# A change to a kernel

A Trainium2 kernel in raw Bass. Each change is traced through the code before it is run; then its result is given, and at the end why.

## The inputs

From the reference program:

~~~python
D_MODEL = 1024
BATCH = 1
SEQ = 256
DEPTH = 2
GRID_W = 64
CTX_LEN = 256
N_MIXERS = 3
MOD_CHUNKS = 6
NORM_EPS = 1e-6
SGU_CHUNK = 128
SGU_WIDTH = 2 * D_MODEL
SGU_GROUPS = 8
SGU_GROUP_DIM = SGU_WIDTH // SGU_GROUPS
POOL_WINDOWS = (2, 4, 8, 16)
POOL_WIDTH = D_MODEL
POOL_GROUPS = len(POOL_WINDOWS)
POOL_GROUP_DIM = POOL_WIDTH // POOL_GROUPS
HEAD_DIM = 128
N_Q_HEADS = D_MODEL // HEAD_DIM
N_KV_HEADS = 2
Q_PER_KV = N_Q_HEADS // N_KV_HEADS
AXIS_DIM = HEAD_DIM // 2
ROPE_THETA = 10000.0
ATTN_BLOCK = 128
PEER_HEADS = 8
PEER_KEYS = 128
PEER_EXPERTS = PEER_KEYS * PEER_KEYS
PEER_TOPK = 16
PEER_QDIM = 256
PEER_HALF = PEER_QDIM // 2
PEER_CHUNK = 128
kernel_name = 'hybrid_diffusion_sgu_pool_gqa_peer'
_drawn_inputs = setup_inputs
def setup_inputs(seed: int = 0) -> dict:
    key = jax.random.key(seed)
    ks = iter(jax.random.split(key, 32))
    def nrm(shape, scale):
        return jax.random.normal(next(ks), shape, jnp.float32) * scale
    d = D_MODEL
    n_sgu = len(range(0, DEPTH, N_MIXERS))
    n_pool = len(range(1, DEPTH, N_MIXERS))
    n_attn = len(range(2, DEPTH, N_MIXERS))
    qkv_w = (N_Q_HEADS + 2 * N_KV_HEADS) * HEAD_DIM
    return {
        'x': nrm((BATCH, SEQ, d), 1.0),
        'c': nrm((BATCH, d), 1.0),
        'ctx': nrm((BATCH, CTX_LEN, d), 1.0),
        'c_ctx': nrm((d,), 1.0),
        'ada_w': nrm((DEPTH, d, MOD_CHUNKS * d), 0.5 * d ** -0.5),
        'ada_b': nrm((DEPTH, MOD_CHUNKS * d), 0.02),
        'norm1_g': 1.0 + nrm((DEPTH, d), 0.05),
        'norm2_g': 1.0 + nrm((DEPTH, d), 0.05),
        'sgu_w_in': nrm((n_sgu, d, 2 * SGU_WIDTH), d ** -0.5),
        'sgu_v_gain': 1.0 + nrm((n_sgu, SGU_WIDTH), 0.05),
        'sgu_w_s': nrm((n_sgu, SGU_GROUPS, SGU_CHUNK, SGU_CHUNK), SGU_CHUNK ** -0.5),
        'sgu_b_s': 1.0 + nrm((n_sgu, SGU_GROUPS, SGU_CHUNK), 0.05),
        'sgu_w_out': nrm((n_sgu, SGU_WIDTH, d), SGU_WIDTH ** -0.5),
        'pool_w_in': nrm((n_pool, d, POOL_WIDTH), d ** -0.5),
        'pool_w_grp': nrm((n_pool, POOL_GROUPS, POOL_GROUP_DIM, POOL_GROUP_DIM), POOL_GROUP_DIM ** -0.5),
        'pool_scale': 1.0 + nrm((n_pool, POOL_WIDTH), 0.05),
        'pool_w_out': nrm((n_pool, POOL_WIDTH, d), POOL_WIDTH ** -0.5),
        'attn_w_qkv': nrm((n_attn, d, qkv_w), d ** -0.5),
        'attn_q_gain': 1.0 + nrm((n_attn, HEAD_DIM), 0.05),
        'attn_k_gain': 1.0 + nrm((n_attn, HEAD_DIM), 0.05),
        'attn_w_o': nrm((n_attn, N_Q_HEADS * HEAD_DIM, d), (N_Q_HEADS * HEAD_DIM) ** -0.5),
        'peer_w_q': nrm((DEPTH, d, PEER_HEADS * PEER_QDIM), d ** -0.5),
        'peer_k1': nrm((DEPTH, PEER_HEADS, PEER_KEYS, PEER_HALF), PEER_HALF ** -0.5),
        'peer_k2': nrm((DEPTH, PEER_HEADS, PEER_KEYS, PEER_HALF), PEER_HALF ** -0.5),
        'peer_u': nrm((DEPTH, PEER_EXPERTS, d), d ** -0.5),
        'peer_v': nrm((DEPTH, PEER_EXPERTS, d), PEER_HEADS ** -0.5),
        'final_gain': 1.0 + nrm((d,), 0.05),
    }
def setup_inputs(seed=0):
    import zlib
    import numpy as np
    out = dict(_drawn_inputs(seed))
    spreads = {}
    factors = {'norm2_g': 2.966, 'sgu_v_gain': 4.01, 'sgu_b_s': 4.168, 'pool_scale': 4.04}
    for name, (base, spread) in spreads.items():
        noise = np.random.default_rng([zlib.crc32(name.encode()), seed]).standard_normal(out[name].shape)
        drawn = base * np.exp(spread * noise) if base else spread * noise
        out[name] = __import__('jax').numpy.asarray(drawn.astype(out[name].dtype))
    for name, factor in factors.items():
        out[name] = (out[name] * factor).astype(out[name].dtype)
    return out
~~~

## The kernel

This version passes the check below. Parts that the changes do not touch are left out, as marked.

~~~python
from contextlib import ExitStack
import concourse.bass as bass
import numpy as np
from concourse import mybir
P = 128
D = 1024
KT = D // P
T = 256
TT = T // P
LAYERS = 2
CHUNKS = 6
EPS = 1e-6
SGU_W = 2048
SGU_FT = SGU_W // P
SGU_G = 8
HEADS = 8
KEYS = 128
TOPK = 16
HK = HEADS * TOPK
PG = 4
PAD = 8
EXP_TILES = KEYS
RAW = 4
BANKS = 4
HALF = 512
ADA_AT = 32
BAND = KEYS // 2
GRP = 8
NGRP = T // GRP
PAIRS = NGRP // 2
POOL_ORDER = [6, 7, 4, 5, 2, 3, 0, 1]
STREAM = [("w_v", 0, 16), ("w_u", 0, 16), ("w_out", 0, 16), ("w_q", 0, 16), ("u", 0, EXP_TILES), ("v", 0, EXP_TILES),
          ("p_in", 1, 8), ("p_out", 1, 8), ("w_q", 1, 16), ("u", 1, EXP_TILES), ("v", 1, EXP_TILES)]
BASE = {}
TOTAL = 0
for _name, _layer, _tiles in STREAM:
    BASE[_name, _layer] = TOTAL
    TOTAL += _tiles
def build(nc, xt_d, c_d, ada_d, adab_d, n1_d, n2_d, fg_d, w_in_d, vg_d, ws_d, bs_d, w_out_d, p_in_d, p_grp_d,
          ps_d, p_out_d, w_q_d, k1_d, k2_d, u_d, v_d, out_d):
    fp32, f32r, bf16, u32 = mybir.dt.float32, mybir.dt.float32r, mybir.dt.bfloat16, mybir.dt.uint32
    ALU, ACT, AX = mybir.AluOpType, mybir.ActivationFunctionType, mybir.AxisListType
    ds = bass.ds
    stream_dram = {("w_v", 0): w_in_d[SGU_FT:2 * SGU_FT], ("w_u", 0): w_in_d[0:SGU_FT], ("w_out", 0): w_out_d,
                   ("p_in", 1): p_in_d, ("p_out", 1): p_out_d}
    for layer in range(LAYERS):
        stream_dram["w_q", layer] = w_q_d[layer]
        stream_dram["u", layer] = u_d[layer]
        stream_dram["v", layer] = v_d[layer]
    ctx = ExitStack()
    with ctx:
        def sb(name, shape, dt=fp32, at=None):
            return (at or ctx).enter_context(nc.sbuf_tensor(name, shape, dt))
        def sem(name):
            return ctx.enter_context(nc.semaphore(name))
        XT = sb("XT", [P, KT, T])
        raw = [sb(f"raw{s}", [P, KT * P]) for s in range(RAW)]
        wH = [sb(f"wH{s}", [P, HALF], f32r) for s in range(4)]
        wL = [sb(f"wL{s}", [P, HALF], f32r) for s in range(4)]
        hH = sb("hH", [P, KT, T], f32r)
        hL = sb("hL", [P, KT, T], f32r)
        gateH = [sb(f"gateH{x}", [P, T], f32r) for x in range(2)]
        gateL = [sb(f"gateL{x}", [P, T], f32r) for x in range(2)]
        oneB = [sb(f"oneB{x}", [P, KEYS, GRP], bf16) for x in range(2)]
        with ExitStack() as one:
            rstd = sb("rstd", [P, T], at=one)
            std = sb("std", [P, T], at=one)
            sel = sb("sel", [P, 3, TT, HK], at=one)
# ... lines 69 to 74 left out
        iota_g = sb("iota_g", [P, KEYS, GRP], bf16)
        mod = sb("mod", [P, LAYERS * CHUNKS * KT])
        adab = sb("adab", [P, LAYERS * CHUNKS * KT])
        n1 = sb("n1", [P, LAYERS * KT])
        n2 = sb("n2", [P, LAYERS * KT])
# ... lines 80 to 95 left out
        with ExitStack() as mix:
            UV = sb("UV", [P, 32, T], at=mix)
# ... lines 98 to 105 left out
            Z = sb("Z", [P, KT, PAD + T + PAD], at=mix)
# ... lines 107 to 117 left out
        with ExitStack() as tk:
            sb("under_topk", [P, 80 * T], at=tk)
            S = sb("S", [P, TT, 2 * HEADS, KEYS], at=tk)
# ... lines 121 to 124 left out
            C = sb("C", [P, HEADS, TOPK * TOPK], at=tk)
            M = sb("M", [P, HK // 2, TOPK], at=tk)
# ... lines 127 to 131 left out
        with ExitStack() as rr:
            R = sb("R", [P, EXP_TILES, T], at=rr)
# ... lines 134 to 136 left out
        ring = [ctx.enter_context(nc.psum_tensor(f"ring{b}", [P, 512], fp32)) for b in range(BANKS)]
        O = [ctx.enter_context(nc.psum_tensor(f"O{b}", [P, 512], fp32)) for b in range(4)]
# ... lines 139 to 142 left out
        s_const = sem("s_const")
        s_silu = sem("s_silu")
        s_ada = [sem(f"s_ada{x}") for x in range(4)]
        s_acc = sem("s_acc")
        s_acc2 = sem("s_acc2")
        s_modp = sem("s_modp")
        s_mod = sem("s_mod")
        s_raw = [sem(f"s_raw{x}") for x in range(RAW)]
        s_h = sem("s_h")
        s_l0 = sem("s_l0")
        s_l1 = sem("s_l1")
        s_pe = sem("s_pe")
        s_bank_a = sem("s_bank_a")
        s_bank_v = sem("s_bank_v")
        s_res = sem("s_res")
        s_sq = sem("s_sq")
        s_ms = sem("s_ms")
        s_std = sem("s_std")
        s_xn = sem("s_xn")
        s_hf = sem("s_hf")
# ... lines 163 to 195 left out
        def pool_bank(n):
            return O[n % 4]
        def score_bank(b, tt):
            return O[2 * (b % 2) + tt]
        def modcol(layer, chunk, j=0, n=KT):
            at = (layer * CHUNKS + chunk) * KT + j
            return mod[:, at:at + n]
# ... lines 203 to 205 left out
        FIRST, SMALL = 16 * len(first_loads), 16 * len(small_loads)
        NORMS = 2 * LAYERS + 1
        ADA_FRONT, ADA_MLP, ADA_V = 2 * KT, 3 * KT, 7 * KT
        ADA_EARLY = 9
        ADA_SPANS = ((24, 60, 0), (64, 112, 3))
        ADA_SLOTS = tuple(s for s in range(12) if s % 3 < 2)
        W_V, W_U, W_OUT = BASE["w_v", 0], BASE["w_u", 0], BASE["w_out", 0]
        ACT_EVACS = 32
        ACT_PER_LAYER = 16 + EXP_TILES
        @block.sync
        def _(sp):
            def load(src, base, i, s, first=False):
                if not first:
                    sp.wait_ge(s_l0, 4 * i + (base + s - 3))
                    sp.wait_ge(s_l1, 4 * i + (base + s - 3))
                tile = src[s] if first else src[ds(4 * i + s, 1)]
                sp.dma_start(raw[s % RAW][:, :], tile).then_inc(s_raw[s % RAW], 16)
            def load_ada(m, s, first=False):
                if not first:
                    sp.wait_ge(s_acc, m - 3)
                sp.dma_start(ada[s][:, :], ada_d[m] if isinstance(m, int) else ada_d[ds(m, 1)]).then_inc(s_ada[s], 16)
            def load_ada_v(m, s):
                sp.wait_ge(s_acc, m - 3)
                sp.dma_start(ada_v[s][:, :], ada_d[ds(m, 1)]).then_inc(s_ada[s], 16)
            for dst, src in first_loads:
                sp.dma_start(dst, src).then_inc(s_first, 16)
            for s in range(4):
                load_ada(s, s, first=True)
            sp.dma_start(XT[:, :, :], xt_d).then_inc(s_x, 16)
            with sp.Fori(1, ADA_FRONT // 4) as i:
                for s in range(4):
                    load_ada(4 * i + s, s)
            for s in range(RAW):
                load(stream_dram["w_v", 0], 0, 0, s, first=True)
            for s in range(4):
                load_ada(ADA_FRONT + s, s)
            for dst, src in small_loads:
                sp.dma_start(dst, src).then_inc(s_small, 16)
            with sp.Fori(1, 16 // 4) as i:
                for s in range(4):
# ... lines 246 to 251 left out
            with sp.Fori((ADA_MLP - 16) // 4, 16 // 4) as i:
                for s in range(4):
                    load(stream_dram["w_u", 0], W_U, i, s)
            sp.dma_start(keys[:, 0], k1_d[0]).then_inc(s_keys, 16)
            sp.dma_start(keys[:, 1], k2_d[0]).then_inc(s_keys, 16)
            for name, layer, tiles in STREAM[2:]:
                src, base = stream_dram[name, layer], BASE[name, layer]
# ... lines 259 to 273 left out
            for p in range(4):
                sp.wait_ge(s_hf, 4 * (NORMS - 1) + p + 1)
                sp.dma_start(out_d[:, 2 * p:2 * p + 2, :], hf[:, 2 * p:2 * p + 2, :]).then_inc(s_out, 16)
            sp.wait_ge(s_out, 64)
        @block.gpsimd
        def _(pool):
            pool.memset(ident[:, :], 0.0).then_inc(s_const, 1)
            pool.memset(mean_w[:, :], 1.0 / D).then_inc(s_const, 1)
            pool.memset(eps[:, :], EPS).then_inc(s_const, 1)
            pool.memset(ones[:, :], 1.0).then_inc(s_const, 1)
            pool.iota(iota[:, :], [[1, KEYS]], base=0, channel_multiplier=0,
                      allow_small_or_imprecise_dtypes=True).then_inc(s_const, 1)
            pool.wait_ge(s_const, 5)
            pool.affine_select(out=ident[:, :], in_=ident[:, :], compare_op=ALU.not_equal, fill=1.0, base=0,
                               pattern=[[-1, P]], channel_multiplier=1).then_inc(s_const, 1)
            def low_second(base, i, s):
                slot = (2 * s + 1) % 4
                pool.wait_ge(s_h, 8 * i + (2 * (base + s) + 2))
                nc.gpsimd.tensor_tensor(wL[slot][:, :], raw[s % RAW][:, HALF:2 * HALF], wH[slot][:, :].bitcast(fp32),
                                        ALU.subtract).then_inc(s_l1, 1)
            def low_gated(layer, i, s):
                pool.wait_ge(s_gH2, 4 * i + (layer * EXP_TILES + s + 1))
                pool.wait_ge(s_const, 6)
                nc.gpsimd.tensor_tensor(gateL[s % 2][:, :], R[:, ds(4 * i + s, 1), :].rearrange("p a t -> p (a t)"),
                                        gateH[s % 2][:, :].bitcast(fp32), ALU.subtract).then_inc(s_gL2, 1)
            low_second(0, 0, 0)
            low_second(0, 0, 1)
            for layer in range(LAYERS):
                start, v = (0, BASE["p_in", 1])[layer], BASE["v", layer]
                with pool.Fori(start // 4, v // 4) as i:
                    for s in range(4):
                        low_second(0, i, s + 2)
                low_gated(layer, 0, 0)
                low_gated(layer, 0, 1)
                for lo, hi in ((0, 29), (29, 30), (30, 31)):
                    with pool.Fori(lo, hi) as i:
                        for s in range(4):
                            low_gated(layer, i, s + 2)
                            low_second(v, i, s + 2)
                    if layer == 0 and lo == 0:
                        pool.wait_ge(s_acc, ADA_FRONT + ADA_MLP + ADA_V)
                        pool.dma_start(UV[:, 0:8, :], p_grp_d).then_inc(s_late, 16)
                    if layer == 0 and lo == 29:
                        pool.dma_start(keys[:, 0], k1_d[1]).then_inc(s_late, 16)
                        pool.dma_start(keys[:, 1], k2_d[1]).then_inc(s_late, 16)
                for s in range(4):
                    if s < 2:
                        low_gated(layer, 31, s + 2)
                    if layer < LAYERS - 1 or s < 2:
                        low_second(v, 31, s + 2)
        @block.scalar
        def _(act):
            def split_high(base, i, s, halves=(0, 1)):
                for half in halves:
                    q = 8 * i + (2 * (base + s) + half)
                    if half == 0:
                        act.wait_ge(s_raw[s % RAW], 16 * i + (base + s) // 4 * 16 + 16)
                    if not (isinstance(q, int) and q < 4):
                        act.wait_ge(s_pe, q - 3)
                    nc.scalar.activation(wH[(2 * s + half) % 4][:, :], raw[s % RAW][:, half * HALF:half * HALF + HALF],
                                         ACT.Copy).then_inc(s_h, 1)
            def ahead(base, i, s):
                split_high(base, i, s + 2)
            def square(j):
                return nc.scalar.activation(sq[:, j, :], XT[:, j, :], ACT.Square).then_inc(s_sq, 1)
            def root(n):
                act.wait_ge(s_ms, n + 1)
                nc.scalar.activation(std[:, :], O[0][:, 0:T], ACT.Sqrt, bias=eps[:, :]).then_inc(s_std, 1)
            def norm(n):
                if n > 0:
                    root(n)
                else:
                    act.wait_ge(s_mod, 1)
                for p in range(4):
                    act.wait_ge(s_xn, 4 * n + p + 1)
                    for k in (2 * p, 2 * p + 1):
                        if n == NORMS - 1:
                            ins = nc.scalar.activation(hf[:, k, :], sq[:, k, :], ACT.Copy, scale=fg[:, k:k + 1])
                        else:
                            ins = nc.scalar.activation(hf[:, k, :], sq[:, k, :], ACT.Identity,
                                                       bias=modcol(n // 2, 3 * (n % 2), k, 1), scale=gs[:, n, k:k + 1])
                    ins.then_inc(s_hf, 1)
                    if n < NORMS - 1:
                        act.wait_ge(s_hf, 4 * n + p + 1)
                        nc.scalar.activation(hH[:, 2 * p:2 * p + 2, :], hf[:, 2 * p:2 * p + 2, :], ACT.Copy)\
                            .then_inc(s_hH, 1)
            def gated_high(f, count):
                act.wait_ge(s_gf, count)
                nc.scalar.activation(gH[:, f, :], UV[:, SGU_FT + f, :], ACT.Copy).then_inc(s_gH, 1)
            def warm():
                nc.scalar.activation(tick[:, 6:7], eps[:, :], ACT.Gelu)
# ... lines 365 to 374 left out
            for layer in range(LAYERS):
# ... lines 376 to 429 left out
                def experts(lo, hi):
                    with act.Fori(lo // 4, hi // 4) as i:
                        for s in range(4):
                            ahead(BASE["u", layer], i, s)
                            nc.scalar.activation(R[:, ds(4 * i + s, 1), :], ring[s][:, 0:T], ACT.Gelu)\
                                .then_inc(s_bank_a, 1)
# ... lines 436 to 440 left out
                experts(52, 80)
                act.wait_ge(s_sel, layer + 1)
                experts(80, 128)
                act.wait_ge(s_gated, NGRP * (2 * layer + 1))
                def split_gated(i, s):
                    nc.scalar.activation(gateH[s % 2][:, :], R[:, ds(4 * i + s, 1), :].rearrange("p a t -> p (a t)"),
                                         ACT.Copy).then_inc(s_gH2, 1)
                def ahead_gated(i, s, band2=False):
                    base = BASE["v", layer]
                    split_high(base, i, s + 2, (0,))
                    if band2:
                        act.wait_ge(s_gated, NGRP * (2 * layer + 2))
                    act.wait_ge(s_pe, 8 * i + 2 * (base + s + 1))
                    act.wait_ge(s_const, 6)
                    split_gated(i, s + 2)
                    split_high(base, i, s + 2, (1,))
                split_gated(0, 0)
                split_gated(0, 1)
                last = BAND // 4 - 1
                with act.Fori(0, last) as i:
                    for s in range(4):
                        ahead_gated(i, s)
                for s in range(4):
                    ahead_gated(last, s, band2=(s == 2))
                with act.Fori(last + 1, 31) as i:
                    for s in range(4):
                        ahead_gated(i, s)
                for s in range(4):
                    if s < 2:
                        ahead_gated(31, s)
                    elif layer < LAYERS - 1:
                        ahead(BASE["v", layer], 31, s)
                act.wait_ge(s_pe, 2 * (BASE["v", layer] + EXP_TILES) - 1)
                for tt in range(TT):
                    nc.scalar.activation(otok[:, tt, 0:512], O[2 * tt][:, :], ACT.Copy).then_inc(s_oc_a, 1)
# ... lines 476 to 479 left out
        @block.vector
        def _(dve):
            steps = [0]
            def step(ins):
                steps[0] += 1
                ins.then_inc(s_vstep, 1)
                return steps[0]
            def after(n):
                dve.wait_ge(s_vstep, n)
            def low_first(base, i, s):
                dve.wait_ge(s_h, 8 * i + (2 * (base + s) + 1))
                nc.vector.tensor_tensor(wL[(2 * s) % 4][:, :], raw[s % RAW][:, 0:HALF],
                                        wH[(2 * s) % 4][:, :].bitcast(fp32), ALU.subtract).then_inc(s_l0, 1)
            def ahead(base, i, s):
                low_first(base, i, s + 2)
            def ada_tile(m, s, turn, chunk, k):
                dve.wait_ge(s_ada[s], 16 * turn)
                a, t, w = acc[:, chunk, :], ada[s][:, :], csT[:, k:k + 1]
                if k == 0:
                    nc.vector.tensor_scalar(a, t, w, None, ALU.mult).then_inc(s_acc, 1)
                else:
                    dve.wait_ge(s_acc, m)
                    nc.vector.scalar_tensor_tensor(a, t, w, a, ALU.mult, ALU.add).then_inc(s_acc, 1)
            def ada_tile_v(x, k):
                dve.wait_ge(s_ada[k % 4], 32 * x + 16 * ((ADA_FRONT + ADA_MLP) // 4 + k // 4 + 1))
                a, t, w = acc_v[:, ds(x, 1), :].rearrange("p a d -> p (a d)"), ada_v[k % 4][:, :], csT[:, k:k + 1]
                if k == 0:
                    nc.vector.tensor_scalar(a, t, w, None, ALU.mult).then_inc(s_acc, 1)
                else:
                    dve.wait_ge(s_acc, KT * x + (ADA_FRONT + ADA_MLP + k))
                    nc.vector.scalar_tensor_tensor(a, t, w, a, ALU.mult, ALU.add).then_inc(s_acc, 1)
            def split_sums(x, sums, parts, stages=(0, 1)):
                if 0 in stages:
                    after(step(nc.vector.tensor_copy(parts[:, x, 0, :], sums[:, x, :])))
                    step(nc.vector.tensor_tensor(sums[:, x, :], sums[:, x, :], parts[:, x, 0, :], ALU.subtract))
                if 1 in stages:
                    after(steps[0])
                    after(step(nc.vector.tensor_copy(parts[:, x, 1, :], sums[:, x, :])))
                    nc.vector.tensor_tensor(parts[:, x, 2, :], sums[:, x, :], parts[:, x, 1, :], ALU.subtract)\
                        .then_inc(s_acc2, 1)
            def modulations(n, chunks, bank, norms):
                lo, hi = chunks[0] * KT, (chunks[-1] + 1) * KT
                dve.wait_ge(s_modp, n)
                last = step(nc.vector.tensor_tensor(mod[:, lo:hi], bank[:, 0:hi - lo], adab[:, lo:hi], ALU.add))
                after(last)
                for m in norms:
                    gain = (n1, n2)[m % 2]
                    last = step(nc.vector.scalar_tensor_tensor(gs[:, m, :], modcol(m // 2, 3 * (m % 2) + 1), 1.0,
                                                               gain[:, m // 2 * KT:m // 2 * KT + KT], ALU.add, ALU.mult))
                after(last)
                nc.vector.memset(tick[:, 0:1], 0.0).then_inc(s_mod, 1)
            def norm(n):
                dve.wait_ge(s_std, n + 1)
                after(step(nc.vector.reciprocal(rstd[:, :], std[:, :])))
                def scaled(p):
                    nc.vector.tensor_tensor(sq[:, 2 * p:2 * p + 2, :], XT[:, 2 * p:2 * p + 2, :],
                                            rstd[:, None, :].to_broadcast([P, 2, T]), ALU.mult).then_inc(s_xn, 1)
                def low(p):
                    dve.wait_ge(s_hH, 4 * n + p + 1)
                    nc.vector.tensor_tensor(hL[:, 2 * p:2 * p + 2, :], hf[:, 2 * p:2 * p + 2, :],
                                            hH[:, 2 * p:2 * p + 2, :].bitcast(fp32), ALU.subtract).then_inc(s_hin, 1)
                scaled(0)
                scaled(1)
                if n == NORMS - 1:
                    scaled(2)
                    scaled(3)
                else:
                    if n == 0:
                        for m in range(ADA_EARLY, ADA_FRONT):
                            ada_tile(m, m % 4, m // 4 + 1, m // KT, m % KT)
                        low_first(0, 0, 0)
                        low_first(0, 0, 1)
                        modulations(2, (0, 1), ring[0], (0,))
                    low(0)
                    scaled(2)
                    low(1)
                    scaled(3)
                    low(2)
                    low(3)
            def residual(layer, chunk, j, bank, half=0):
                return nc.vector.scalar_tensor_tensor(XT[:, j, :], bank[:, half * T:half * T + T],
                                                      modcol(layer, chunk, j, 1), XT[:, j, :], ALU.mult, ALU.add)
            dve.wait_ge(s_const, 6)
            nc.vector.tensor_copy(ones_b[:, :], ones[:, :])
            nc.vector.tensor_copy(iota_g[:, :, :], iota[:, :, None].to_broadcast([P, KEYS, GRP]))
            def window_ready(g):
                place, hi_t, lo_t = UV[:, 12, :], UV[:, 13, :], UV[:, 14, :]
                if g == PG - 1:
# ... lines 568 to 570 left out
                    after(step(nc.vector.tensor_scalar(UV[:, 12, P:T], iota[:, :], float(P), None, ALU.add)))
                half = float(1 << g)
                after(steps[0])
                step(nc.vector.tensor_scalar(hi_t, place, half, float(T), ALU.add, ALU.min))
                after(step(nc.vector.tensor_scalar(lo_t, place, -half, 0.0, ALU.add, ALU.max)))
                after(step(nc.vector.tensor_tensor(hi_t, hi_t, lo_t, ALU.subtract)))
                step(nc.vector.reciprocal(UV[:, 8 + g, :], hi_t))
# ... lines 578 to 585 left out
            for layer in range(LAYERS):
                if layer == 0:
# ... lines 588 to 591 left out
                    def gate_tile(f):
                        dve.wait_ge(s_mixed, f + 1)
                        g = f // (SGU_FT // SGU_G)
                        nc.vector.scalar_tensor_tensor(
                            hf[:, f % 8, :].rearrange("p (c t) -> p c t", c=TT),
                            O[f % 4][:, 0:T].rearrange("p (c t) -> p c t", c=TT), vg[:, f:f + 1],
                            bs[:, g:g + 1, :].to_broadcast([P, TT, P]), ALU.mult, ALU.add).then_inc(s_sv, 1)
                    def gate_by(f):
                        dve.wait_ge(s_sv, f + 1)
                        dve.wait_ge(s_bank_a, 4 + SGU_FT + f + 1)
                        nc.vector.tensor_tensor(UV[:, SGU_FT + f, :], hf[:, f % 8, :], UV[:, f, :], ALU.mult)\
                            .then_inc(s_gf, 1)
                    def gated_low(f):
                        dve.wait_ge(s_gH, f + 1)
                        nc.vector.tensor_tensor(gL[:, f, :], UV[:, SGU_FT + f, :], gH[:, f, :].bitcast(fp32),
                                                ALU.subtract).then_inc(s_gL, 1)
                    for t in range(16):
                        ahead(W_U, t // 4, t % 4)
# ... lines 610 to 648 left out
                else:
                    base = BASE["p_in", 1]
                    W = PAD + T + PAD
                    lev = [hf[:, :, :].rearrange("p a b -> p (a b)")[:, a * 2 * W:(a + 1) * 2 * W]
                           .rearrange("p (c w) -> p c w", c=2) for a in range(2)]
                    def pooled_full(n):
                        dve.wait_ge(s_pg, n + 1)
                        nc.vector.tensor_scalar(UV[:, SGU_FT + n, :], pool_bank(n)[:, 0:T],
                                                ps[:, POOL_ORDER[n]:POOL_ORDER[n] + 1], None, ALU.mult).then_inc(s_gf, 1)
                    def pooled_low(n):
                        dve.wait_ge(s_gH, SGU_FT + n + 1)
                        nc.vector.tensor_tensor(gL[:, n, :], UV[:, SGU_FT + n, :], gH[:, n, :].bitcast(fp32),
                                                ALU.subtract).then_inc(s_gL, 1)
                    for j in range(KT):
                        ahead(base, j // 4, j % 4)
# ... lines 664 to 684 left out
                        after(step(nc.vector.tensor_tensor(pooled, lev[cur][:, :, PAD:PAD + T],
                                                           UV[:, 8 + g:9 + g, :].to_broadcast([P, 2, T]), ALU.mult)))
                        nc.vector.tensor_tensor(pooled, pooled, z2[:, :, PAD:PAD + T], ALU.subtract).then_inc(s_pooled, 1)
                        if j > 4:
                            pooled_full(j - 5)
# ... lines 690 to 704 left out
                def top16(values, out_v, out_i):
                    after(step(nc.vector.max(out_v[:, 0:8], values)))
                    a = step(nc.vector.max_index(out_i[:, 0:8], out_v[:, 0:8], values))
                    after(a)
                    after(step(nc.vector.match_replace(values, out_v[:, 0:8], values, -3.0e38)))
                    after(step(nc.vector.max(out_v[:, 8:16], values)))
                    return step(nc.vector.max_index(out_i[:, 8:16], out_v[:, 8:16], values))
                def fetch_scores(b):
                    for tt in range(TT):
                        dve.wait_ge(s_sc, 8 * layer + 2 * b + tt + 1)
                        nc.vector.tensor_copy(S[:, tt, 4 * b:4 * b + 4, :],
                                              score_bank(b, tt)[:, :].rearrange("p (a n) -> p a n", a=4))\
                            .then_inc(s_scc, 1)
                    dve.wait_ge(s_scc, 8 * layer + 2 * b + 2)
                def best_keys(m):
                    tt, j = m // 4 % 2, m // 8 * 4 + m % 4
                    top16(S[:, tt, j, :], top_v[:, tt, j, :], top_i[:, tt, j, :])
# ... lines 722 to 727 left out
                def topk_step(n):
# ... lines 729 to 742 left out
                    elif n == 39:
# ... lines 744 to 748 left out
                        nc.vector.tensor_tensor(ex[:, :, :, :].rearrange("p t h k -> p (t h) k"), b,
                                                b[:, :, 0:1].to_broadcast([P, TT * HEADS, TOPK]),
                                                ALU.subtract).then_inc(s_diff, 1)
                        after(steps[0])
                    elif n == 40:
# ... lines 754 to 777 left out
                def token_row(i, x, row, n):
                    at = selT[:, row, ds(2 * GRP * i + GRP * x, GRP)]
                    return at[:, None, :].to_broadcast([P, n, GRP]) if isinstance(row, int) else \
                        at[:, :, None, :].to_broadcast([P, 3, n, GRP])
                def one_hot(i, x, band, first=False):
                    nc.vector.tensor_tensor(oneB[x][:, :, :], iota_g[:, :, :], token_row(i, x, 1, KEYS), ALU.is_equal)
                    if layer or band or x or not first:
                        dve.wait_ge(s_one, 2 * i + ((2 * layer + band) * NGRP + x))
                    nc.vector.tensor_tensor(oneE[:, :, :], iota_g[:, band * BAND:(band + 1) * BAND, :],
                                            token_row(i, x, 0, BAND), ALU.is_equal).then_inc(s_eq, 1)
                def times_gates(i, x, band):
                    dve.wait_ge(s_eq, 2 * i + ((2 * layer + band) * NGRP + x + 1))
                    nc.vector.tensor_tensor(oneA[x][:, :, :, :], oneE[:, None, :, :].to_broadcast([P, 3, BAND, GRP]),
                                            token_row(i, x, slice(2, 5), BAND), ALU.mult).then_inc(s_one, 1)
                def multiply(i, x, band):
                    dve.wait_ge(s_grid, 2 * i + ((2 * layer + band) * NGRP + x + 1))
                    r = R[:, band * BAND:(band + 1) * BAND, ds(2 * GRP * i + GRP * x, GRP)]
                    nc.vector.tensor_tensor(r, (O, ring)[band][x][:, :].rearrange("p (t n) -> p n t", t=GRP), r,
                                            ALU.mult).then_inc(s_gated, 1)
                def gate_step(i, s, band, first=False, last=False):
                    if s == 0:
                        one_hot(i, 0, band, first)
# ... lines 800 to 847 left out
                def beside_ada(lo, hi, chunk):
                    with dve.Fori(chunk, chunk + (hi - lo) // 12) as x:
                        for s in range(12):
                            i = 3 * x + (lo // 4 - 3 * chunk + s // 4)
                            ahead(base, i, s % 4)
                            if hi < BAND:
                                gate_step(i, s % 4, 1)
                            if s in ADA_SLOTS:
                                ada_tile_v(x, ADA_SLOTS.index(s))
# ... lines 857 to 894 left out
                        dve.wait_ge(s_ot, layer * 4 + j // 2 + 1)
                    residual(layer, 5, j, ring[j // 2], j % 2).then_inc(s_res, 1)
                if layer == 0:
                    window_ready(2)
                norm(2 * layer + 2)
        @block.tensor
        def _(pe):
            mm = nc.tensor.matmul
            def tile_product(base, i, s, bank, xH, xL, k0=0, first=True, last=True, pairs=None):
                for half in range(2):
                    pe.wait_ge((s_l0, s_l1)[half], 4 * i + (base + s + 1))
                    slot = (2 * s + half) % 4
                    for kk in range(4):
                        k = 4 * half + kk
                        if pairs and k % 2 == 0:
                            pe.wait_ge(pairs[0], pairs[1] + pairs[2] * (k // 2 + 1))
                        a, b = wH[slot][:, kk * P:kk * P + P], wL[slot][:, kk * P:kk * P + P]
                        mm(bank[:, 0:T], a, xH[:, k0 + k, :], start=(first and k == 0), stop=False)
                        mm(bank[:, 0:T], a, xL[:, k0 + k, :], start=False, stop=False)
                        ins = mm(bank[:, 0:T], b, xH[:, k0 + k, :], start=False, stop=(last and k == KT - 1))
                    ins.then_inc(s_pe, 1)
            def stage(name, layer, emptied, before, lo=0, hi=None, norm_n=None):
                base = BASE[name, layer]
                tiles = {n: t for n, l, t in STREAM}[name]
                with pe.Fori(lo // 4, (tiles if hi is None else hi) // 4) as i:
                    for s in range(4):
                        pe.wait_ge(emptied, 4 * i + (before + s + 1))
                        tile_product(base, i, s, ring[s], hH, hL,
                                     pairs=(s_hin, 4 * norm_n, 1) if norm_n is not None and s == 0 else None)
            def mean(n, j):
                pe.wait_ge(s_sq, KT * n + j + 1)
                ins = mm(O[0][:, 0:T], mean_w[:, :], sq[:, j, :], start=(j == 0), stop=(j == KT - 1))
                if j == KT - 1:
                    ins.then_inc(s_ms, 1)
            def modulations(sums, lo, hi, summed, bank):
                pe.wait_ge(s_acc, summed)
                for x in range(lo, hi):
                    for j in range(KT):
                        at = KT * (x - lo) + j
                        ins = mm(bank[:, at:at + 1], sums[:, x, j * P:j * P + P], ones[:, :], start=True, stop=True)
                ins.then_inc(s_modp, 1)
            def split_modulations(parts, chunks, ready, bank):
                pe.wait_ge(s_acc2, ready)
                for x in range(chunks):
                    for j in range(KT):
                        at = KT * x + j
                        for part in range(3):
                            ins = mm(bank[:, at:at + 1], parts[:, x, part, j * P:j * P + P], ones_b[:, :],
                                     start=(part == 0), stop=(part == 2))
                ins.then_inc(s_modp, 1)
            def mix_tile(f):
                if f == 0:
                    pe.wait_ge(s_vn, TT)
                if f >= 4:
                    pe.wait_ge(s_sv, f - 3)
                for c in range(TT):
                    ins = mm(O[f % 4][:, c * P:c * P + P], vtok[:, c, f * P:f * P + P],
                             ws[:, f // (SGU_FT // SGU_G), :], start=True, stop=True)
                ins.then_inc(s_mixed, 1)
            def group_product(n):
                f = POOL_ORDER[n]
                pe.wait_ge(s_pooled, n // 2 + 1)
                if n >= 4:
                    pe.wait_ge(s_gf, SGU_FT + n - 3)
                wg = UV[:, 0:8, :].rearrange("p a b -> p (a b)")
                for kk in range(2):
                    at, k = (2 * f + kk) * P, f // 2 * 2 + kk
                    ins = mm(pool_bank(n)[:, 0:T], wg[:, at:at + P], vtok[:, 0, k * T:k * T + T],
                             start=(kk == 0), stop=(kk == 1))
                ins.then_inc(s_pg, 1)
            def scores(layer, j):
                pe.wait_ge(s_bank_a, 4 + ACT_EVACS + ACT_PER_LAYER * layer + j + 1)
                b = j // 4
                if b > 1 and j % 4 == 0:
                    pe.wait_ge(s_scc, 8 * layer + 2 * (b - 1))
                for tt in range(TT):
                    ins = mm(score_bank(b, tt)[:, j % 4 * P:j % 4 * P + P], UV[:, j, tt * P:tt * P + P],
                             keys[:, j % 2, j // 2, :], start=True, stop=True)
                    if j % 4 == 3:
                        ins.then_inc(s_sc, 1)
            pe.wait_ge(s_const, 6)
            for j in range(KT):
# ... lines 977 to 980 left out
            for layer in range(LAYERS):
                if layer == 0:
                    stage("w_v", 0, s_bank_a, 0, norm_n=0)
                    for t in range(16):
                        pe.wait_ge(s_bank_a, 16 + t + 1)
                        tile_product(W_U, t // 4, t % 4, ring[t % 4], hH, hL)
                        if t < 8:
# ... lines 988 to 992 left out
                            for q in range(4):
                                ins = nc.tensor.transpose(O[f][:, q * P:q * P + P],
                                                          UV[:, SGU_FT + 4 * f + q, c * P:c * P + P], ident[:, :])
                            ins.then_inc(s_vt, 1)
                        if t == 9:
                            pe.wait_ge(s_vc, 8)
# ... lines 999 to 1021 left out
                        tile_product(BASE["p_in", 1], j // 4, j % 4, ring[j % 4], hH, hL,
                                     pairs=(s_hin, 8, 1) if j == 0 else None)
# ... lines 1024 to 1048 left out
                def grids(i, x, band):
                    pe.wait_ge(s_one, 2 * i + ((2 * layer + band) * NGRP + x + 1))
                    for t in range(GRP):
                        grid = (O, ring)[band][x][:, t * BAND:(t + 1) * BAND]
                        for part in range(3):
                            ins = mm(grid, oneB[x][:, :, t], oneA[x][:, part, :, t], start=(part == 0), stop=(part == 2))
                    ins.then_inc(s_grid, 1)
                before = ACT_EVACS + ACT_PER_LAYER * layer + 16
                stage("u", layer, s_bank_a, before, 0, 60)
                pe.wait_ge(s_sel, layer + 1)
                for a in range(3):
                    for tt in range(TT):
                        ins = nc.tensor.transpose(O[a][:, tt * P:tt * P + P], sel[:, a, tt, :], ident[:, :])
                ins.then_inc(s_selT, 1)
                stage("u", layer, s_bank_a, before, 60, BAND)
                def grid_step(i, s, band, first=False, last=False):
                    if s == 0 and not first:
                        grids(i - 1, 1, band)
                    if s == (1 if last else 2):
                        grids(i, 0, band)
                    if s == 2 and last:
                        grids(i, 1, band)
                def banded(i, **place):
                    for s in range(4):
                        pe.wait_ge(s_bank_a, 4 * i + (before + BAND + s + 1))
                        tile_product(BASE["u", layer] + BAND, i, s, ring[s], hH, hL)
                        grid_step(i, s, 0, **place)
                banded(0, first=True)
                with pe.Fori(1, PAIRS - 1) as i:
                    banded(i)
                banded(PAIRS - 1, last=True)
                base = BASE["v", layer]
                def values(i, s, first=False, last=False):
                    pe.wait_ge(s_gL2, 4 * i + (layer * EXP_TILES + s + 1))
                    for half in range(2):
                        pe.wait_ge((s_l0, s_l1)[half], 4 * i + (base + s + 1))
                        slot = (2 * s + half) % 4
                        for tt in range(TT):
                            o = O[2 * tt + half]
                            a = gateH[s % 2][:, tt * P:tt * P + P]
                            b = gateL[s % 2][:, tt * P:tt * P + P]
                            mm(o[:, :], a, wH[slot][:, :], start=first, stop=False)
                            mm(o[:, :], a, wL[slot][:, :], start=False, stop=False)
                            ins = mm(o[:, :], b, wH[slot][:, :], start=False, stop=last)
                        ins.then_inc(s_pe, 1)
                for s in range(4):
                    values(0, s, first=(s == 0))
                    if s == 1:
                        pe.wait_ge(s_bank_a, 4 + ACT_EVACS + ACT_PER_LAYER * (layer + 1))
                    grid_step(0, s, 1, first=True)
                with pe.Fori(1, PAIRS - 1) as i:
                    for s in range(4):
                        values(i, s)
                        grid_step(i, s, 1)
                for s in range(4):
                    values(PAIRS - 1, s)
                    grid_step(PAIRS - 1, s, 1, last=True)
                with pe.Fori(PAIRS, 31) as i:
                    for s in range(4):
                        values(i, s)
# ... lines 1109 to 1115 left out
                for j in range(KT):
# ... lines 1117 to 1121 left out
                    if j % 2:
                        ins.then_inc(s_ot, 1)
                for j in range(KT):
                    mean(2 * layer + 2, j)
def tiles_of(w, n_in):
    n = w.shape[-1]
    w = w.reshape(n_in, KT, P, n // P, P).transpose(3, 0, 2, 1, 4)
    return np.ascontiguousarray(w.reshape(n // P * n_in, P, KT * P))
def kernel(**inputs):
# ... lines 1131 to 1133 left out
    def cols(w):
        return np.ascontiguousarray(w.reshape(-1, P).T)
# ... lines 1136 to 1150 left out
        "p_in": tiles_of(a["pool_w_in"][0], 1)[POOL_ORDER],
# ... lines 1152 to 1163 left out
    args = [nc.dram_tensor(f"in_{k}", v.shape, mybir.dt.from_np(v.dtype), kind="ExternalInput").ap()
            for k, v in arrays.items()]
    out = nc.dram_tensor("out_t", (P, KT, T), mybir.dt.float32, kind="ExternalOutput").ap()
# ... lines 1167 to 1170 left out
~~~

## The check

Each version is built for the chip and then run in the instruction-level simulator with its race detector on. The run must end, and the outputs must be finite and agree with the reference within bounds. A version can fail by a data race, a semaphore race, a deadlock, NaN or inf, wrong values, a read of memory that it has not written, or a refusal by the build. The simulator fills memory that was never written with NaN and refuses most reads of bytes that still belong to an earlier tile.

## Change 1, to the kernel above

~~~diff
--- before.py
+++ after.py
@@ -55,8 +55,8 @@
             return ctx.enter_context(nc.semaphore(name))
         XT = sb("XT", [P, KT, T])
         raw = [sb(f"raw{s}", [P, KT * P]) for s in range(RAW)]
-        wH = [sb(f"wH{s}", [P, HALF], f32r) for s in range(4)]
-        wL = [sb(f"wL{s}", [P, HALF], f32r) for s in range(4)]
+        wH = [sb(f"wH{s}", [P, KT * P], f32r) for s in range(2)]
+        wL = [sb(f"wL{s}", [P, KT * P], f32r) for s in range(2)]
         hH = sb("hH", [P, KT, T], f32r)
         hL = sb("hL", [P, KT, T], f32r)
         gateH = [sb(f"gateH{x}", [P, T], f32r) for x in range(2)]
@@ -149,8 +149,7 @@
         s_mod = sem("s_mod")
         s_raw = [sem(f"s_raw{x}") for x in range(RAW)]
         s_h = sem("s_h")
-        s_l0 = sem("s_l0")
-        s_l1 = sem("s_l1")
+        s_low = sem("s_low")
         s_pe = sem("s_pe")
         s_bank_a = sem("s_bank_a")
         s_bank_v = sem("s_bank_v")
@@ -216,8 +215,7 @@
         def _(sp):
             def load(src, base, i, s, first=False):
                 if not first:
-                    sp.wait_ge(s_l0, 4 * i + (base + s - 3))
-                    sp.wait_ge(s_l1, 4 * i + (base + s - 3))
+                    sp.wait_ge(s_low, 4 * i + (base + s - 3))
                 tile = src[s] if first else src[ds(4 * i + s, 1)]
                 sp.dma_start(raw[s % RAW][:, :], tile).then_inc(s_raw[s % RAW], 16)
             def load_ada(m, s, first=False):
@@ -286,41 +284,26 @@
             pool.wait_ge(s_const, 5)
             pool.affine_select(out=ident[:, :], in_=ident[:, :], compare_op=ALU.not_equal, fill=1.0, base=0,
                                pattern=[[-1, P]], channel_multiplier=1).then_inc(s_const, 1)
-            def low_second(base, i, s):
-                slot = (2 * s + 1) % 4
-                pool.wait_ge(s_h, 8 * i + (2 * (base + s) + 2))
-                nc.gpsimd.tensor_tensor(wL[slot][:, :], raw[s % RAW][:, HALF:2 * HALF], wH[slot][:, :].bitcast(fp32),
-                                        ALU.subtract).then_inc(s_l1, 1)
             def low_gated(layer, i, s):
                 pool.wait_ge(s_gH2, 4 * i + (layer * EXP_TILES + s + 1))
                 pool.wait_ge(s_const, 6)
                 nc.gpsimd.tensor_tensor(gateL[s % 2][:, :], R[:, ds(4 * i + s, 1), :].rearrange("p a t -> p (a t)"),
                                         gateH[s % 2][:, :].bitcast(fp32), ALU.subtract).then_inc(s_gL2, 1)
-            low_second(0, 0, 0)
-            low_second(0, 0, 1)
             for layer in range(LAYERS):
-                start, v = (0, BASE["p_in", 1])[layer], BASE["v", layer]
-                with pool.Fori(start // 4, v // 4) as i:
-                    for s in range(4):
-                        low_second(0, i, s + 2)
                 low_gated(layer, 0, 0)
                 low_gated(layer, 0, 1)
                 for lo, hi in ((0, 29), (29, 30), (30, 31)):
                     with pool.Fori(lo, hi) as i:
                         for s in range(4):
                             low_gated(layer, i, s + 2)
-                            low_second(v, i, s + 2)
                     if layer == 0 and lo == 0:
                         pool.wait_ge(s_acc, ADA_FRONT + ADA_MLP + ADA_V)
                         pool.dma_start(UV[:, 0:8, :], p_grp_d).then_inc(s_late, 16)
                     if layer == 0 and lo == 29:
                         pool.dma_start(keys[:, 0], k1_d[1]).then_inc(s_late, 16)
                         pool.dma_start(keys[:, 1], k2_d[1]).then_inc(s_late, 16)
-                for s in range(4):
-                    if s < 2:
-                        low_gated(layer, 31, s + 2)
-                    if layer < LAYERS - 1 or s < 2:
-                        low_second(v, 31, s + 2)
+                for s in range(2):
+                    low_gated(layer, 31, s + 2)
         @block.scalar
         def _(act):
             def split_high(base, i, s, halves=(0, 1)):
@@ -330,7 +313,7 @@
                         act.wait_ge(s_raw[s % RAW], 16 * i + (base + s) // 4 * 16 + 16)
                     if not (isinstance(q, int) and q < 4):
                         act.wait_ge(s_pe, q - 3)
-                    nc.scalar.activation(wH[(2 * s + half) % 4][:, :], raw[s % RAW][:, half * HALF:half * HALF + HALF],
+                    nc.scalar.activation(wH[s % 2][:, half * HALF:half * HALF + HALF], raw[s % RAW][:, half * HALF:half * HALF + HALF],
                                          ACT.Copy).then_inc(s_h, 1)
             def ahead(base, i, s):
                 split_high(base, i, s + 2)
@@ -447,13 +430,14 @@
                                          ACT.Copy).then_inc(s_gH2, 1)
                 def ahead_gated(i, s, band2=False):
                     base = BASE["v", layer]
-                    split_high(base, i, s + 2, (0,))
+                    split_high(base, i, s + 2, (0, 1) if band2 else (0,))
                     if band2:
                         act.wait_ge(s_gated, NGRP * (2 * layer + 2))
                     act.wait_ge(s_pe, 8 * i + 2 * (base + s + 1))
                     act.wait_ge(s_const, 6)
                     split_gated(i, s + 2)
-                    split_high(base, i, s + 2, (1,))
+                    if not band2:
+                        split_high(base, i, s + 2, (1,))
                 split_gated(0, 0)
                 split_gated(0, 1)
                 last = BAND // 4 - 1
@@ -486,12 +470,12 @@
                 return steps[0]
             def after(n):
                 dve.wait_ge(s_vstep, n)
-            def low_first(base, i, s):
-                dve.wait_ge(s_h, 8 * i + (2 * (base + s) + 1))
-                nc.vector.tensor_tensor(wL[(2 * s) % 4][:, :], raw[s % RAW][:, 0:HALF],
-                                        wH[(2 * s) % 4][:, :].bitcast(fp32), ALU.subtract).then_inc(s_l0, 1)
+            def low(base, i, s):
+                dve.wait_ge(s_h, 8 * i + (2 * (base + s) + 2))
+                nc.vector.tensor_tensor(wL[s % 2][:, :], raw[s % RAW][:, :], wH[s % 2][:, :].bitcast(fp32),
+                                        ALU.subtract).then_inc(s_low, 1)
             def ahead(base, i, s):
-                low_first(base, i, s + 2)
+                low(base, i, s + 2)
             def ada_tile(m, s, turn, chunk, k):
                 dve.wait_ge(s_ada[s], 16 * turn)
                 a, t, w = acc[:, chunk, :], ada[s][:, :], csT[:, k:k + 1]
@@ -534,7 +518,7 @@
                 def scaled(p):
                     nc.vector.tensor_tensor(sq[:, 2 * p:2 * p + 2, :], XT[:, 2 * p:2 * p + 2, :],
                                             rstd[:, None, :].to_broadcast([P, 2, T]), ALU.mult).then_inc(s_xn, 1)
-                def low(p):
+                def low_h(p):
                     dve.wait_ge(s_hH, 4 * n + p + 1)
                     nc.vector.tensor_tensor(hL[:, 2 * p:2 * p + 2, :], hf[:, 2 * p:2 * p + 2, :],
                                             hH[:, 2 * p:2 * p + 2, :].bitcast(fp32), ALU.subtract).then_inc(s_hin, 1)
@@ -547,15 +531,15 @@
                     if n == 0:
                         for m in range(ADA_EARLY, ADA_FRONT):
                             ada_tile(m, m % 4, m // 4 + 1, m // KT, m % KT)
-                        low_first(0, 0, 0)
-                        low_first(0, 0, 1)
+                        low(0, 0, 0)
+                        low(0, 0, 1)
                         modulations(2, (0, 1), ring[0], (0,))
-                    low(0)
+                    low_h(0)
                     scaled(2)
-                    low(1)
+                    low_h(1)
                     scaled(3)
-                    low(2)
-                    low(3)
+                    low_h(2)
+                    low_h(3)
             def residual(layer, chunk, j, bank, half=0):
                 return nc.vector.scalar_tensor_tensor(XT[:, j, :], bank[:, half * T:half * T + T],
                                                       modcol(layer, chunk, j, 1), XT[:, j, :], ALU.mult, ALU.add)
@@ -901,14 +885,13 @@
         def _(pe):
             mm = nc.tensor.matmul
             def tile_product(base, i, s, bank, xH, xL, k0=0, first=True, last=True, pairs=None):
+                pe.wait_ge(s_low, 4 * i + (base + s + 1))
                 for half in range(2):
-                    pe.wait_ge((s_l0, s_l1)[half], 4 * i + (base + s + 1))
-                    slot = (2 * s + half) % 4
                     for kk in range(4):
                         k = 4 * half + kk
                         if pairs and k % 2 == 0:
                             pe.wait_ge(pairs[0], pairs[1] + pairs[2] * (k // 2 + 1))
-                        a, b = wH[slot][:, kk * P:kk * P + P], wL[slot][:, kk * P:kk * P + P]
+                        a, b = wH[s % 2][:, k * P:k * P + P], wL[s % 2][:, k * P:k * P + P]
                         mm(bank[:, 0:T], a, xH[:, k0 + k, :], start=(first and k == 0), stop=False)
                         mm(bank[:, 0:T], a, xL[:, k0 + k, :], start=False, stop=False)
                         ins = mm(bank[:, 0:T], b, xH[:, k0 + k, :], start=False, stop=(last and k == KT - 1))
@@ -1080,16 +1063,17 @@
                 base = BASE["v", layer]
                 def values(i, s, first=False, last=False):
                     pe.wait_ge(s_gL2, 4 * i + (layer * EXP_TILES + s + 1))
+                    pe.wait_ge(s_low, 4 * i + (base + s + 1))
                     for half in range(2):
-                        pe.wait_ge((s_l0, s_l1)[half], 4 * i + (base + s + 1))
-                        slot = (2 * s + half) % 4
+                        high = wH[s % 2][:, half * HALF:half * HALF + HALF]
+                        rest = wL[s % 2][:, half * HALF:half * HALF + HALF]
                         for tt in range(TT):
                             o = O[2 * tt + half]
                             a = gateH[s % 2][:, tt * P:tt * P + P]
                             b = gateL[s % 2][:, tt * P:tt * P + P]
-                            mm(o[:, :], a, wH[slot][:, :], start=first, stop=False)
-                            mm(o[:, :], a, wL[slot][:, :], start=False, stop=False)
-                            ins = mm(o[:, :], b, wH[slot][:, :], start=False, stop=last)
+                            mm(o[:, :], a, high, start=first, stop=False)
+                            mm(o[:, :], a, rest, start=False, stop=False)
+                            ins = mm(o[:, :], b, high, start=False, stop=last)
                         ins.then_inc(s_pe, 1)
                 for s in range(4):
                     values(0, s, first=(s == 0))
~~~

### Trace

1. The diff, hunk by hunk.
 - `wH`, `wL`: four tensors of 512 columns become two of 1024.
 - `s_l0`, `s_l1` become one `s_low`.
 - `load` on sync waits on `s_low` alone.
 - GPSIMD loses `low_second` everywhere and keeps `low_gated`.
 - `split_high` writes a half of `wH[s % 2]`.
 - `ahead_gated` with `band2` splits both halves before its `s_gated` wait.
 - Vector: `low_first` becomes `low`, over the whole tile, after both halves; the helper inside `norm` is renamed `low_h`.
 - `tile_product` and `values` wait once on `s_low` and slice the wide tiles.

2. Space and operands. Before: 4 × 512 × 4 = 8192 bytes per partition for each of `wH` and `wL`; after: 2 × 1024 × 4 = 8192. `raw[s % RAW]` is [P, 1024], so `low` has matching shapes. The moving operands `high` and `rest` stay 512 wide and the stationary slices 128 wide. The Vector inputs all start at partition 0. Nothing here is illegal.

3. Slot parity. Every base is a multiple of 8 (0, 16, 32, 48, 64, 192, 320, ...), so `s % 2` is the parity of the global tile number n, also for `s + 2`. Tiles n and n+2 share a slot; producers and consumers agree on it.

4. Is `wH` overwritten while still read? `split_high` for tile n has q = 2n + half and waits `s_pe` for q - 3. Tile 2, half 0: 1, which is tile 0's first half done. Tile 2, half 1: 2, tile 0 done. Tile 100: 197 and 198, the two halves of tile 98. In both PE functions half 0 reads only columns 0 to 511 and increments after them, and the Trainium skill states that matmuls complete in program order. The halves are disjoint columns, so writing the first while PE reads the second is no overlap. Vector's read of tile n-2 ended before PE's `s_low` wait for it. Ordered.

5. Is `wL` overwritten early? `low` waits `s_h` for 2n + 2. Tile 2 waits 6, so half 1 of tile 2 was split, which itself had `s_pe` at least 2: tile 0 fully consumed. Tiles 0 and 1 wait 2 and 4 and have no earlier user. The one wide write is therefore covered by the stronger of the two old conditions.

6. `raw` reuse: the load of tile n waits `s_low` for n - 3, so tile n - 4 was read by Vector, and before that by Scalar through `s_h`. Tile 4 waits 1. This matches four slots. `s_low` has a single incrementing engine, so no two engines can meet the same wait.

7. First tiles and names. In `norm(0)`, `low(0, 0, 0)` and `low(0, 0, 1)` now reach the outer function, since the local one is `low_h`. They need `s_h` of 2 and 4; q = 0 to 3 have no `s_pe` wait, and GPSIMD needed the same counts before. The exact Scalar lines for those first calls are left out. All printed uses of the old names are replaced.

8. Can Vector's longer wait close a cycle? `low` for n+2 formerly needed half 0 of PE tile n; now it needs all of tile n. Bank waits, `s_sel`, `grids` and `s_gL2` stand before a tile's first half or after its end, so half 0 finishing already required them. Inside a tile only `pairs` waits remain. For `s_hin`, `norm` runs all four `low_h` before returning, and its only weight lows are tiles 0 and 1, which need no PE tile. For `w_out` and `p_out` the matching Vector and PE order is left out (lines 610 to 648, 690 to 704, 999 to 1021, 1024 to 1048), so a fine interleave with `gated_low` cannot be settled. In the printed pool loop `ahead(base, j)` depends only on a `p_in` tile.

9. Does PE's earlier wait close a cycle? Half 0 of tile n now needs Scalar's half 1 of n, which needs PE tile n-2. PE has passed that. Between halves in an ordinary `ahead_gated(i, s)` Scalar waits `s_pe` for 8i + 2(base+s+1), equal to half 1's own q - 3, and `s_const`. No new blocker appears.

10. The `band2` point, layer 0, i = 15, s = 2, v tile 64. If half 1 stayed after the `s_gated` wait of 64, Vector's `low` for tile 64 could wait for Scalar, and Scalar for Vector's last `multiply`. The change splits both halves first: half 1 waits for PE tile 62, which needs `s_gL2` of 63 and `s_low` of 63, both available without gate 64. Then Scalar waits for `s_gated`. At s = 3, tile 65's half 0 was already behind that wait in the old code, and Vector's old first-half low needed it, so `ahead(15, 3)` gains no later dependency than before. `gate_step` is partly left out, but this comparison does not rest on its body. The hoist closes the cycle.

11. Removed GPSIMD waits. `gateL` for tile n needs PE finished with n-2: `low_gated` waits `s_gH2` for n + 1, and Scalar's `split_gated` had waited for PE tile n-2. The loops give 2, then 31 × 4, then 2 = 128 tiles per layer, so `s_gL2` reaches 128 and 256 as PE expects.

12. The late DMAs. `UV[:, 0:8, :]` lies under R tiles 0 to 7 as the overlays are written. At the DMA, `low_gated` has passed tile 4·28 + 3 + 2 = 117. Its `s_gH2` wait implies PE tile 115 and through it `s_gL2` of 116, so GPSIMD's own reads of tiles 0 to 7 are complete, and Scalar's too. The `s_acc` wait stays. `keys` is rewritten later still, after layer 0's scores by the same chain. The removed waits protected nothing else visible.

13. Tail. Layer 1 ends with Scalar splitting through v tile 127, at `ahead_gated(31, 1)`; sums and PSUM accumulation order are unchanged in `values` and `tile_product`, so the numbers should agree.

14. Weighing. The riskiest new access is Vector's whole-tile write of `wL[s % 2]`, closed by `dve.wait_ge(s_h, 8 * i + (2 * (base + s) + 2))` with Scalar's `q - 3` wait behind it. The riskiest order is the `band2` wait, closed by `(0, 1) if band2 else (0,)`. The remaining doubt is the unseen interleave around `w_out` and `p_out`, which would show as a hang. The forecast is a pass.

Verdict before the run: it passes the check (chance of passing: 87 in 100).

### Result

The version passed the check. It also gave the right result on a Trainium2 chip.

## Why change 1 passed

A near version deadlocked:

~~~text
DeadlockException: Deadlock detected!
simulate(): machine quiescent with 9 timeline(s) still parked — deadlock:
  Core 0: ACT waits for DVE, DVE waits for ACT.
  The program has branches, so an instruction said to be still to come may never run.
  Core 0: ACT is stuck at I-2383 (EventSemaphore, just before kernel.py:429): s_gated (Sem150) is 62 and must be >= 64. DVE I-5061 (TensorTensor, kernel.py:778) would add 1, but comes 1 instruction after I-5059, where DVE is stuck; 13 more instructions would add to it.
[cut]
~~~

From that version to this one:

~~~diff
--- before.py
+++ after.py
@@ -431,5 +431,5 @@
                 def ahead_gated(i, s, band2=False):
                     base = BASE["v", layer]
-                    split_high(base, i, s + 2, (0,))
+                    split_high(base, i, s + 2, (0, 1) if band2 else (0,))
                     if band2:
                         act.wait_ge(s_gated, NGRP * (2 * layer + 2))
@@ -437,5 +437,6 @@
                     act.wait_ge(s_const, 6)
                     split_gated(i, s + 2)
-                    split_high(base, i, s + 2, (1,))
+                    if not band2:
+                        split_high(base, i, s + 2, (1,))
                 split_gated(0, 0)
                 split_gated(0, 1)
~~~

The riskiest place is `ahead_gated(last, s, band2=(s == 2))`. There Scalar prepares v tile 4·15 + 4 = 64 and waits for `s_gated`, which is 64 in layer 0.

Before the change, Vector's `low_first` needed only half 0, split ahead of that wait; half 1 belonged to GPSIMD's `low_second`. The new `low` waits for `2 * (base + s) + 2`, so it needs both halves, while Vector also runs the `multiply` calls that increment `s_gated`.

The near version left half 1 behind the wait. Its run stopped with Scalar stuck at `s_gated` 62 of 64 and Vector waiting for Scalar, one instruction before I-5061, which would add 1. The message does not name Vector's wait; it is likely `low`'s `s_h` wait for tile 64.

`(0, 1) if band2 else (0,)` splits both halves first, and `if not band2:` stops a second split. Half 1 then needs only `s_pe` through tile 62. That tile follows `grids(15, 0, 1)`, which the old half 0 already needed.

The rule comes from the code and the message: no split that Vector needs before its last `multiply` may stand behind Scalar's wait for that `multiply`. Reuse of the wide slots stays ordered by `q - 3` and by `low`'s full `s_h` count.

The trace in hindsight. Step 10 decided it: it named the cycle and the hoist that opens it, and the near run shows that cycle. One count in it is false: `values` for tile 62 waits on `s_low` for 4·15 + (192 + 2 + 1) = 255, since `s_low` counts every streamed tile, not 63; the argument does not rest on that number.

Step 10 is incomplete. It lists `s_gL2` of 63 and `s_low` of 63 for PE tile 62, but `grid_step(15, 1, 1, last=True)` puts `grids(15, 0, 1)` before that tile, and this needs `s_one` of 63 in layer 0. The old half 0 waited for tile 62's first half, so the dependency is not new. Where Vector's `times_gates` falls is in the left-out part of `gate_step`.

Step 8 left the `w_out` and `p_out` interleave open; the passing run shows no hang there. Step 7 left Scalar's first splits unseen; that run settles them too.

To carry over. When two half-tile consumers are merged into one that needs both halves, look for any wait the producer makes between the halves, and check whether the merged consumer's engine must run past its new wait to satisfy it.
